# A change to a kernel

A Trainium2 kernel in Tile. Each change is traced through the code before it is run; then its result is given, and at the end why.

## The inputs

From the reference program:

~~~python
D_MODEL = 1024
BATCH = 1
SEQ = 512
DEPTH = 1
DA_HEADS = 8
DA_DK = 64
DA_DV = 2 * DA_DK
Q_BLOCK = 128
ML_HEADS = 4
ML_DK = 128
ML_DV = 256
ML_CHUNK = 128
CONV_K = 4
PEER_HEADS = 8
PEER_TOPK = 16
N_KEYS = 128
N_EXPERTS = N_KEYS * N_KEYS
PEER_DKEY = 128
PEER_CHUNK = 128
DA_QK_W = DA_HEADS * 2 * DA_DK
DA_V_W = DA_HEADS * DA_DV
ML_QK_W = ML_HEADS * ML_DK
ML_V_W = ML_HEADS * ML_DV
IN_SIZES = (DA_QK_W, DA_QK_W, DA_V_W, ML_QK_W, ML_QK_W, ML_V_W, ML_V_W,
            ML_HEADS, ML_HEADS, D_MODEL, D_MODEL)
IN_W = sum(IN_SIZES)
ALPHA = (2 * DEPTH) ** 0.25
BETA = (8 * DEPTH) ** -0.25
LN_EPS = 1e-5
kernel_name = "hybrid_diffattn_mlstm_peer_deepnorm_adaln"
_drawn_inputs = setup_inputs
def setup_inputs(seed: int = 0) -> dict:
    key = jax.random.key(seed)
    ks = jax.random.split(key, 26)
    f32 = jnp.float32
    nrm = lambda k, shape, s: jax.random.normal(k, shape, f32) * s
    gain = lambda k, shape: 1.0 + 0.02 * jax.random.normal(k, shape, f32)
    b_if = jnp.stack([0.1 * jax.random.normal(ks[4], (DEPTH, ML_HEADS), f32),
                      jnp.linspace(3.0, 6.0, ML_HEADS, dtype=f32)[None, :]
                      + 0.1 * jax.random.normal(ks[5], (DEPTH, ML_HEADS), f32)], axis=1)
    return {
        "x": nrm(ks[0], (BATCH, SEQ, D_MODEL), 1.0),
        "c": nrm(ks[1], (BATCH, D_MODEL), 1.0),
        "w_ada": nrm(ks[2], (DEPTH, D_MODEL, 6 * D_MODEL), 0.5 * D_MODEL ** -0.5),
        "b_ada": nrm(ks[3], (DEPTH, 6 * D_MODEL), 0.02),
        "w_in": nrm(ks[6], (DEPTH, D_MODEL, IN_W), D_MODEL ** -0.5),
        "b_if": b_if,
        "conv_w": nrm(ks[7], (DEPTH, CONV_K, 2 * ML_QK_W), CONV_K ** -0.5),
        "conv_b": nrm(ks[8], (DEPTH, 2 * ML_QK_W), 0.02),
        "da_lambda": nrm(ks[9], (DEPTH, 4, DA_DK), 0.1),
        "da_subln_g": gain(ks[10], (DEPTH, DA_DV)),
        "ml_norm_g": gain(ks[11], (DEPTH, ML_V_W)),
        "w_br_attn": nrm(ks[12], (DEPTH, DA_V_W, D_MODEL), BETA * DA_V_W ** -0.5),
        "w_br_mlstm": nrm(ks[13], (DEPTH, ML_V_W, D_MODEL), BETA * ML_V_W ** -0.5),
        "w_out": nrm(ks[14], (DEPTH, D_MODEL, D_MODEL), BETA * D_MODEL ** -0.5),
        "ln1_g": gain(ks[15], (DEPTH, D_MODEL)),
        "ln1_b": nrm(ks[16], (DEPTH, D_MODEL), 0.02),
        "peer_wq": nrm(ks[17], (DEPTH, D_MODEL, PEER_HEADS * PEER_DKEY), D_MODEL ** -0.5),
        "peer_keys": nrm(ks[18], (DEPTH, 2, N_KEYS, PEER_DKEY // 2), (PEER_DKEY // 2) ** -0.5),
        "peer_u": nrm(ks[19], (DEPTH, N_EXPERTS, D_MODEL), D_MODEL ** -0.5),
        "peer_v": nrm(ks[20], (DEPTH, N_EXPERTS, D_MODEL), BETA * PEER_HEADS ** -0.5),
        "ln2_g": gain(ks[21], (DEPTH, D_MODEL)),
        "ln2_b": nrm(ks[22], (DEPTH, D_MODEL), 0.02),
    }
def setup_inputs(seed=0):
    import zlib
    import numpy as np
    out = dict(_drawn_inputs(seed))
    spreads = {}
    factors = {'b_ada': 8.0,
     'b_if': 3.12,
     'conv_w': 5.294,
     'conv_b': 64.0,
     'da_lambda': 8.0,
     'da_subln_g': 61.728,
     'ml_norm_g': 64.0,
     'ln1_g': 7.963,
     'ln1_b': 7.982,
     'ln2_g': 7.468,
     'ln2_b': 7.748,
     'peer_wq': 4.786,
     'peer_keys': 4.757,
     'peer_u': 5.278,
     'peer_v': 4.678}
    for name, (base, spread) in spreads.items():
        noise = np.random.default_rng([zlib.crc32(name.encode()), seed]).standard_normal(out[name].shape)
        drawn = base * np.exp(spread * noise) if base else spread * noise
        out[name] = __import__('jax').numpy.asarray(drawn.astype(out[name].dtype))
    for name, factor in factors.items():
        out[name] = (out[name] * factor).astype(out[name].dtype)
    return out
~~~

## The kernel

This version passes the check below. Parts that the changes do not touch are left out, as marked.

~~~python
import numpy as np
import concourse.bacc as _bacc
import concourse.bass as bass
import concourse.tile as _tile
from concourse import mybir
from concourse.bass_utils import run_bass_kernel_spmd as _run
F32 = mybir.dt.float32
F16 = mybir.dt.float16
BF16 = mybir.dt.bfloat16
U32 = mybir.dt.uint32
AF = mybir.ActivationFunctionType
ALU = mybir.AluOpType
AX = mybir.AxisListType
PSUM = bass.MemoryType.PSUM
DRAM = bass.MemoryType.DRAM
D = 1024
T = 512
NT = 4
NJ = 8
HA = 8
HM = 4
ALPHA = 2.0 ** 0.25
EPS = 1e-5
NEG = -1.0e30
S_ACT = 16.0
S_W = 256.0
S_U = 64.0
S_V = 16.0
S_G = 4096.0
S_AT = 32768.0
S_Y = 4.0
S_WT = 4.0
Z = 1.0 / (S_ACT * S_W)
N1 = 72
OGN = [3, 3, 7, 7]
FILL_A = 2000
FILL_B = 2560
FILL_E = 6000
FILL_M = 1280
FILL_G = 640
FILL_S = 5000
FILL_R = 1600
FILL_H = 7000
DBG = {}
class Ordered:
    def __init__(self, tc):
        self.tc, self.prev = tc, None
    def _link(self, r):
        i = r.ins
        if self.prev is not None:
            self.tc.add_manual_dep(
                i, self.prev.name,
                mybir.DependencyInfo(mybir.DependencyClass.NoSync, mybir.DependencyReason.DATA),
                reason="order")
        self.prev = i
    def matmul(self, *a, **k):
        self._link(self.tc.nc.tensor.matmul(*a, **k))
    def transpose(self, *a, **k):
        self._link(self.tc.nc.tensor.transpose(*a, **k))
def body(tc, x, c, w_ada, b_ada, wz, wif, b_if, conv_w, conv_b, lam, subg, mlg,
         wba, wbm, wout, ln1g, ln1b, wq, keys, u, v, ln2g, ln2b, out):
    nc = tc.nc
    V, A, G = nc.vector, nc.scalar, nc.gpsimd
    pool = tc.tile_pool
    P = Ordered(tc)
    def dump(name, ap):
        if name in DBG:
            nc.sync.dma_start(DBG[name], ap)
    with pool(name="cst", bufs=1) as cst, pool(name="wts", bufs=1) as wts, \
# ... lines 70 to 72 left out
        def big(shape, dt, name):
            return bg.tile(shape, dt, name=name, tag="big", bufs=4)
        def t4(name, shape=(128, 1024), dt=F32):
            return wk.tile(list(shape), dt, name=name, tag="t4", bufs=4)
        def t2(name, shape=(128, T), dt=F32):
            return wk.tile(list(shape), dt, name=name, tag="t2", bufs=6)
        def small(name, n, bufs=4, dt=F32):
            return wk.tile([128, n], dt, name=name, tag=name, bufs=bufs)
        def ps_mm():
            return psp.tile([128, 512], F32, name="mm", tag="mm", bufs=2)
        def ps_s():
            return psp.tile([128, 512], F32, name="s", tag="s", bufs=3)
        def ps_tr():
            return psp.tile([128, 4, 128], F32, name="tr", tag="tr", bufs=2)
        def ps_o():
            return psp.tile([128, 512], F32, name="o", tag="o", bufs=1)
        jp = cst.tile([128, 128], F32, name="jp")
        G.iota(jp, pattern=[[1, 128]], base=0, channel_multiplier=-1,
               allow_small_or_imprecise_dtypes=True)
        ident = cst.tile([128, 128], F32, name="ident")
        V.tensor_scalar(ident, jp, 0.0, None, op0=ALU.is_equal)
        identb = cst.tile([128, 128], BF16, name="identb")
        V.tensor_scalar(identb, jp, 0.0, None, op0=ALU.is_equal)
        tri = cst.tile([128, 128], F32, name="tri")
        V.tensor_scalar(tri, jp, 0.0, None, op0=ALU.is_ge)
        negm = cst.tile([128, 128], BF16, name="negm")
        V.tensor_scalar(negm, jp, 0.0, NEG, op0=ALU.is_gt, op1=ALU.mult)
        ones = cst.tile([128, 128], F32, name="ones")
        V.memset(ones, 1.0)
        mhalf = cst.tile([128, 16], F32, name="mhalf")
        V.memset(mhalf, -0.5)
        def rsqrt(o, i):
            G.tensor_tensor(o, i, mhalf[:, :i.shape[1]], op=ALU.pow)
        def split(hi, lo, src, scale):
            A.activation(hi, src, AF.Copy, scale=scale)
            V.scalar_tensor_tensor(lo, src, scale, hi, op0=ALU.mult, op1=ALU.subtract)
        def load_w(piece, scale):
            raw = wts.tile([128, 1024], F32, name="raw", tag="raw", bufs=3)
            nc.sync.dma_start(raw, piece)
            hi = wts.tile([128, 1024], F16, name="whi", tag="whi", bufs=8)
            lo = wts.tile([128, 1024], F16, name="wlo", tag="wlo", bufs=8)
            split(hi, lo, raw, scale)
            return hi, lo
        def mm3_one(ps, op, first, last):
            ah, al, bh, bl = op
            P.matmul(ps, ah, bh, start=first, stop=False)
            P.matmul(ps, ah, bl, start=False, stop=False)
            P.matmul(ps, al, bh, start=False, stop=last)
        def mm3(ps, ops):
            n = len(ops)
            for i, op in enumerate(ops):
                mm3_one(ps, op, i == 0, i == n - 1)
        def mm3_gen(ps, ops):
            n = len(ops)
            for i, op in enumerate(ops):
                mm3_one(ps, op, i == 0, i == n - 1)
                yield 3 * op[2].shape[-1] / 2.4
        class Filler:
            def __init__(self):
                self.q = []
                self.done = set()
            def add(self, key, gen):
                self.q.append((key, gen))
            def step(self):
                while self.q:
                    key, g = self.q[0]
                    r = next(g, None)
                    if r is not None:
                        return r
                    self.done.add(key)
                    self.q.pop(0)
                return None
            def run(self, ns):
                while ns > 0:
                    r = self.step()
                    if r is None:
                        return
                    ns -= r
            def need(self, key):
                while key not in self.done:
                    if self.step() is None:
                        assert key in self.done, key
            def drain(self):
                while self.step() is not None:
                    pass
        F = Filler()
        def ln_stats(xt):
            st = wk.tile([128, 2, 6], F32, name="bst", tag="bst", bufs=2)
            for k in range(2):
                V.bn_stats(st[:, k], xt[:, k * 512:(k + 1) * 512])
            mv = small("mv", 2)
            V.bn_aggr(mv, st)
            ve = small("ve", 1)
            V.tensor_scalar(ve, mv[:, 1:2], EPS, None, op0=ALU.add)
            rs = small("rs", 1)
            rsqrt(rs, ve)
            return mv[:, 0:1], rs
        def normed(o, xt):
            mu, rs = ln_stats(xt)
            V.tensor_scalar(o, xt, mu, rs, op0=ALU.subtract, op1=ALU.mult)
        def normed_act(o, xt):
            mu, rs = ln_stats(xt)
            nb = small("nb", 1)
            V.scalar_tensor_tensor(nb, mu, -1.0, rs, op0=ALU.mult, op1=ALU.mult)
            A.activation(o, xt, AF.Identity, scale=rs, bias=nb)
        def zops(w, a, lo=0, hi=T):
            return [(w[0][:, j * 128:(j + 1) * 128], w[1][:, j * 128:(j + 1) * 128],
                     a[:, 0, j, lo:hi], a[:, 1, j, lo:hi]) for j in range(NJ)]
        def tok_op(a, w, j, t):
            ts = slice(t * 128, (t + 1) * 128)
            cs = slice((j % 2) * 512, (j % 2 + 1) * 512)
            return (a[:, 0, j, ts], a[:, 1, j, ts], w[j // 2][0][:, cs], w[j // 2][1][:, cs])
        cb = t4("cb")
        nc.sync.dma_start(cb, c.to_broadcast([128, 1024]))
        nx = big([128, NT, 1024], F32, "nx")
        for t in range(NT):
            nc.sync.dma_start(nx[:, t], x[t * 128:(t + 1) * 128])
        badac = cst.tile([128, 48], F32, name="badac")
        nc.sync.dma_start(badac, b_ada)
        def mod_cols(k, name, plus):
            return (cst.tile([128, 8], F32, name="mr" + name),
                    cst.tile([128, 8], F32, name="mc" + name), k, plus)
        def mod_col(m, j, w=None):
            raw_, o, k, plus = m
            if w is None:
                w = wts.tile([128, 1024], F32, name="wad", tag="raw", bufs=3)
            nc.sync.dma_start(w, w_ada[8 * k + j])
            V.scalar_tensor_tensor(w, w, 0.5, silc, op0=ALU.mult, op1=ALU.mult,
                                   accum_out=raw_[:, j:j + 1])
            V.scalar_tensor_tensor(o[:, j:j + 1], raw_[:, j:j + 1], plus,
                                   badac[:, 8 * k + j:8 * k + j + 1], op0=ALU.add, op1=ALU.add)
# ... lines 204 to 209 left out
        def mod_apply(hT, j, ps, sc, sh, lo=0, hi=T):
            f = t2("hf")
            n = hi - lo
            A.activation(f[:, :n], ps, AF.Identity, scale=sc[1][:, j:j + 1], bias=sh[1][:, j:j + 1])
            split(hT[:, 0, j, lo:hi], hT[:, 1, j, lo:hi], f[:, :n], S_ACT)
        def gate_row(m, r):
            for hf in range(2):
                ps = ps_tr()
                for j in range(4):
                    P.transpose(ps[:, j], m[1][:, 4 * hf + j:4 * hf + j + 1].to_broadcast([128, 128]),
                                ident)
                A.activation(r[:, hf * 512:(hf + 1) * 512], ps.rearrange("p a b -> p (a b)"), AF.Copy)
        with pool(name="fr", bufs=1) as fr:
            silc = fr.tile([128, 1024], F32, name="silc")
# ... lines 224 to 228 left out
            vA = keep.tile([128, 2, NT, 1024], F16, name="vA", tag="kA")
            def ev_v(t, b, ps):
                s = slice(b * 512, (b + 1) * 512)
                split(vA[:, 0, t, s], vA[:, 1, t, s], ps, Z * S_ACT)
# ... lines 233 to 235 left out
            def first_j(j):
                for (b, t), ps in zip(first, fps):
                    mm3_one(ps, tok_op(h1T, wv[b], j, t), j == 0, j == NJ - 1)
# ... lines 239 to 259 left out
            ld = cst.tile([128, 8], F32, name="ld")
# ... lines 261 to 268 left out
            ikl = cst.tile([128, 1], F32, name="ikl")
            V.tensor_scalar(ikl, ld[:, 5:6], 1.0, 512.0, op0=ALU.add, op1=ALU.mult)
            alf = cst.tile([128, 2], F32, name="alf")
            V.reciprocal(alf[:, 0:1], ikl)
            V.tensor_mul(alf[:, 1:2], ld[:, 4:5], alf[:, 0:1])
            sg = cst.tile([128, 1], F32, name="sg")
# ... lines 275 to 278 left out
            wifs = cst.tile([128, 2, 8, 8], F16, name="wifs")
            split(wifs[:, 0], wifs[:, 1], wifr.rearrange("p (a b) -> p a b", a=8), S_W)
            bifr = cst.tile([128, 8], F32, name="bifr")
            nc.sync.dma_start(bifr, b_if.to_broadcast([128, 8]))
            cw = cst.tile([128, 8, 4], F32, name="cw")
            nc.sync.dma_start(cw, conv_w)
            V.tensor_scalar(cw, cw, Z, None, op0=ALU.mult)
            cbi = cst.tile([128, 8], F32, name="cbi")
            nc.sync.dma_start(cbi, conv_b)
            mg = cst.tile([128, 8], F32, name="mg")
            nc.sync.dma_start(mg, mlg)
            V.tensor_scalar(mg, mg, 0.5 * S_Y, None, op0=ALU.mult)
            def tok_group(w, t, b, evict):
                ps = ps_mm()
                yield from mm3_gen(ps, [tok_op(h1T, w, j, t) for j in range(NJ)])
                evict(t, b, ps)
            def tok_block(p0, b, evict):
                w = [load_w(wz[p0 + 4 * b + k], S_W) for k in range(4)]
                for t in range(NT):
                    yield from tok_group(w, t, b, evict)
            def col_group(piece, evict):
                ps = ps_mm()
                yield from mm3_gen(ps, zops(load_w(piece, S_W), h1T))
                evict(ps)
            yaT = big([128, 2, HA, T], F16, "yaT")
            Q, K = {}, {}
            def ev_qk(dst, h, nm):
                def f(ps):
                    t_ = fr.tile([128, 2, T], F16, name=nm, tag="qk", bufs=10)
                    split(t_[:, 0], t_[:, 1], ps, Z * S_ACT)
                    dst[h] = t_
                return f
            SCO = 1.0 / (S_AT * S_ACT)
            st_ = {}
            def at_s(h, i):
# ... lines 314 to 316 left out
                if i == 0:
                    st_[h, "sums"] = wk.tile([128, 2, 4], F32, name="sums", tag="sums", bufs=3)
# ... lines 319 to 343 left out
            def at_t(h, i):
                a_ = st_[h, i]
                tp = ps_tr()
                for kt in range(i + 1):
                    P.transpose(tp[:, kt], a_[:, kt * 128:(kt + 1) * 128], ident)
                aT = fr.tile([128, 2, 4, 128], F16, name="aT", tag="aT", bufs=2)
                split(aT[:, 0, :i + 1], aT[:, 1, :i + 1], tp[:, :i + 1], S_AT)
                st_[h, i] = aT
# ... lines 352 to 380 left out
            def at_y(h):
                ob = st_[h, "ob"]
                tp = ps_tr()
                for i in range(NT):
                    P.transpose(tp[:, i], ob[:, i], ident)
                tpf = tp.rearrange("p a b -> p (a b)")
                A.activation(yaT[:, 0, h], tpf, AF.Identity, scale=sg, bias=0.0)
                V.scalar_tensor_tensor(yaT[:, 1, h], tpf, sg, yaT[:, 0, h],
                                       op0=ALU.mult, op1=ALU.subtract)
            vM = keep.tile([128, 2, NT, HM, 258], F16, name="vM", tag="kB")
            V.memset(vM[:, 0, :, :, 256:257], S_ACT)
            V.memset(vM[:, 1, :, :, 256:257], 0.0)
            gt = cst.tile([128, 12, 4, 4], F32, name="gt")
            zif = cst.tile([128, 4, 8], F32, name="zif")
            ac = cst.tile([128, 4, 4, 4], F32, name="ac")
            nMT = fr.tile([4, 512], F32, name="nMT")
# ... lines 397 to 422 left out
            def gates_b():
                ps = ps_mm()
                P.matmul(ps[:, 0:16], tri, lff, start=True, stop=True)
                P.matmul(ps[:, 16:32], ones, lff, start=True, stop=True)
                V.tensor_copy(b_.rearrange("p a b -> p (a b)"), ps[:, 0:16])
                V.tensor_copy(bL.rearrange("p a b -> p (a b)"), ps[:, 16:32])
                V.tensor_sub(al, zif[:, :, 0:4], b_)
                for cp in range(4):
                    V.tensor_copy(ac[:, cp, cp], al[:, cp])
                    for cc in range(cp + 1, 4):
                        V.tensor_add(ac[:, cp, cc], ac[:, cp, cc - 1], bL[:, cc - 1])
                yield 100
            def gates_c():
# ... lines 436 to 441 left out
                MT = t2("MT", (4, 4, 128))
                mp = small("mp", 4, 1)
                for cc in range(4):
                    V.tensor_tensor_scan(MT[:, cc], abT[0][:, cc], abT[0][:, cc],
                                         0.0 if cc == 0 else mp[0:4, cc - 1:cc],
                                         op0=ALU.max, op1=ALU.max)
                    V.tensor_add(mp[0:4, cc:cc + 1], MT[:, cc, 127:128], abT[1][:, cc, 127:128])
                V.tensor_scalar(nMT, MT.rearrange("p a b -> p (a b)"), -1.0, None, op0=ALU.mult)
                yield 500
            def gates_d():
                ps = ps_tr()
                for cc in range(4):
                    P.transpose(ps[:, cc, 0:4], nMT[:, cc * 128:(cc + 1) * 128], ident[0:4, 0:4])
                V.tensor_sub(fl, ps[:, :, 0:4], b_)
                V.tensor_scalar(fl, fl, 88.0, None, op0=ALU.min)
                A.activation(fl, fl, AF.Exp)
                yield 200
            def ev_vm(t, b, ps):
                pv = ps.rearrange("p (a b) -> p a b", a=2)
                split(vM[:, 0, t, 2 * b:2 * b + 2, 0:256], vM[:, 1, t, 2 * b:2 * b + 2, 0:256], pv,
                      Z * S_ACT)
            OG = []
            def ev_o(t, b, ps):
                if not OG:
                    OG.append(big([128, NT, 1024], F32, "og"))
                s = slice(b * 512, (b + 1) * 512)
                A.activation(OG[0][:, t, s], ps, AF.Tanh, scale=0.5 * Z)
                V.tensor_scalar(OG[0][:, t, s], OG[0][:, t, s], 1.0, None, op0=ALU.add)
            MQ, MK, MQK = {}, {}, []
            def ev_conv(dst, h, ch, nm):
                def f(ps):
                    a_ = t2("cva")
                    V.tensor_scalar(a_, ps, cw[:, ch, 3:4], cbi[:, ch:ch + 1], op0=ALU.mult, op1=ALU.add)
                    for d in (1, 2, 3):
                        V.scalar_tensor_tensor(a_[:, d:], ps[:, :T - d], cw[:, ch, 3 - d:4 - d],
                                               a_[:, d:], op0=ALU.mult, op1=ALU.add)
                    th = t2("cvt")
                    A.activation(th, a_, AF.Tanh, scale=0.5)
                    V.scalar_tensor_tensor(a_, th, 1.0, a_, op0=ALU.add, op1=ALU.mult)
                    if not MQK:
                        MQK.append(big([128, 8, 2, T], F16, "mqk"))
                    t_ = MQK[0][:, ch]
                    split(t_[:, 0], t_[:, 1], a_, 0.5 * S_ACT)
                    dst[h] = t_
                return f
            PTs, NUM, YT, YB = {}, {}, {}, {}
            def ml_m(h):
                nM = ps_tr().rearrange("p a b -> p (a b)")
                P.matmul(nM, ident[0:4, h:h + 1].to_broadcast([4, 128]), nMT, start=True, stop=True)
                Es = []
                for cp in range(4):
                    n = 128 * (4 - cp)
                    E = t2("E")
                    for cc in range(cp, 4):
                        V.tensor_scalar(E[:, (cc - cp) * 128:(cc - cp + 1) * 128],
                                        nM[:, cc * 128:(cc + 1) * 128], ac[:, cp, cc, h:h + 1], 0.0,
                                        op0=ALU.add, op1=ALU.min)
                    A.activation(E[:, :n], E[:, :n], AF.Exp)
                    V.tensor_mul(E[:, :128], E[:, :128], tri)
                    Es.append(E)
                PTs[h] = Es
            def ml_s(h, cp):
                q, k = MQ[h], MK[h]
                E = PTs[h][cp]
                n = 128 * (4 - cp)
                sm = ps_s()
                cs = slice(cp * 128, (cp + 1) * 128)
                mm3(sm[:, :n], [(k[:, 0, cs], k[:, 1, cs], q[:, 0, cp * 128:], q[:, 1, cp * 128:])])
                V.scalar_tensor_tensor(E[:, :n], sm[:, :n], 128.0 ** -0.5 / (S_ACT * S_ACT * 16.0),
                                       E[:, :n], op0=ALU.mult, op1=ALU.mult)
                pt = fr.tile([128, 2, T], F16, name="PT", tag="qk", bufs=10)
                split(pt[:, 0, :n], pt[:, 1, :n], E[:, :n], 1.0)
                PTs[h][cp] = pt
            def ml_v(h, cc):
                PT = PTs[h]
                num = ps_s()
                mm3(num[:, :257], [(PT[cp][:, 0, (cc - cp) * 128:(cc - cp + 1) * 128],
                                    PT[cp][:, 1, (cc - cp) * 128:(cc - cp + 1) * 128],
                                    vM[:, 0, cp, h, :257], vM[:, 1, cp, h, :257])
                                   for cp in range(cc + 1)])
                if cc == 0:
                    YB[h] = (t4("ymb", (128, 4, 256)), wk.tile([128, 6, 4], F32, name="q4", tag="q4",
                                                              bufs=2))
                yb, q4 = YB[h]
                A.activation(yb[:, cc], num[:, :256], AF.Copy)
                A.activation(q4[:, 1, cc:cc + 1], num[:, 256:257], AF.Abs)
                sq = small("sqm", 256, 1, BF16)
                A.activation(sq, yb[:, cc], AF.Square, accum_out=q4[:, 0, cc:cc + 1])
# ... lines 530 to 543 left out
            def ml_y(h):
                if not ymTl:
                    ymTl.append(keep.tile([128, 2, 8, T], F16, name="ymT", tag="kA"))
# ... lines 547 to 558 left out
            def merge_gate(j, br):
                def f(ps):
                    g_ = t4("gg", (128, T))
                    A.activation(g_, ps, AF.Tanh, scale=0.5 * Z)
                    gsave[j, br] = g_
                return col_group(wz[48 + 2 * j + br], f)
            def merge_br(j, br):
                w_, src = ((wba, yaT), (wbm, ymTl[0] if ymTl else None))[br]
                ps = ps_s()
                yield from mm3_gen(ps, zops(load_w(w_[j], S_W), src))
                g_ = gsave[j, br]
                V.scalar_tensor_tensor(g_, g_, 1.0, ps, op0=ALU.add, op1=ALU.mult)
                if br == 1:
                    if not yTl:
                        yTl.append(big([128, 2, NJ, T], F16, "yT"))
                    acc = gsave[j, 0]
                    V.tensor_add(acc, acc, g_)
                    split(yTl[0][:, 0, j], yTl[0][:, 1, j], acc, 0.5 / S_W)
            def rest_of_v():
                for t in (2, 3):
                    yield from tok_group(wv[1], t, 1, ev_v)
            cur = {"n": 0, "w": None}
            def next_tok(p0, evict):
                n = cur["n"] % 8
                cur["n"] += 1
                b, t = divmod(n, 4)
                if t == 0:
                    cur["w"] = [load_w(wz[p0 + 4 * b + k], S_W) for k in range(4)]
                yield from tok_group(cur["w"], t, b, evict)
            F.add("v", rest_of_v())
            extra = [("vm", next_tok(24, ev_vm)) for _ in range(8)]
            for m in range(HM):
                extra.append((("mq", m), col_group(wz[40 + 2 * m], ev_conv(MQ, m, m, "mq"))))
                extra.append((("mk", m), col_group(wz[41 + 2 * m], ev_conv(MK, m, 4 + m, "mk"))))
            gates = {0: gates_a, 1: gates_b, 2: gates_c, 3: gates_d}
            for h in range(HA):
                F.add(("q", h), col_group(wz[8 + 2 * h], ev_qk(Q, h, "q")))
                F.add(("k", h), col_group(wz[9 + 2 * h], ev_qk(K, h, "k")))
                if h in gates:
                    F.add("g", gates[h]())
                if h > 0:
                    for e in extra[2 * h - 2:2 * h]:
                        F.add(*e)
            for e in extra[14:]:
                F.add(*e)
            for g in range(8):
                F.add(("og", g), next_tok(32, ev_o))
            F.add("m", merge_gate(0, 0))
            F.add("m", merge_br(0, 0))
            F.add("m", merge_gate(0, 1))
            F.need(("k", 0))
            F.run(FILL_A)
            steps = [(h, i) for h in range(HA) for i in range(NT)]
            for n in range(len(steps) + 6):
                if n < len(steps):
                    h, i = steps[n]
                    F.need(("k", h))
                    at_s(h, i)
                F.run(FILL_B)
                if 0 <= n - 2 < len(steps):
                    at_t(*steps[n - 2])
                F.run(FILL_B)
# ... lines 621 to 645 left out
            dump("ymT", ymTl[0])
            for j in range(NJ):
                if j > 0:
                    F.add("m", merge_gate(j, 0))
# ... lines 650 to 652 left out
                for m in (gt1, sc2, sh2, gt2):
                    mod_col(m, j)
                F.drain()
            yT = yTl[0]
            dump("yT", yT)
            rows = big([128, 3, 1024], F32, "rows")
            g1r, lg, lb = rows[:, 0], rows[:, 1], rows[:, 2]
            nc.sync.dma_start(lg, ln1g.to_broadcast([128, 1024]))
            nc.sync.dma_start(lb, ln1b.to_broadcast([128, 1024]))
            ax1 = keep.tile([128, NT, 1024], F32, name="ax1", tag="kA")
            h2T = keep.tile([128, 2, NJ, T], F16, name="h2T", tag="kB")
            wo = [load_w(wout[k], S_W) for k in range(8)]
            n2 = big([128, NT, 1024], F32, "n2")
            def out_tile(t):
                xt = t4("xt2")
                nc.sync.dma_start(xt, x[t * 128:(t + 1) * 128])
                pre = t4("pre")
                for b in range(2):
                    s = slice(b * 512, (b + 1) * 512)
                    ps = ps_mm()
                    mm3(ps, [tok_op(yT, wo[4 * b:4 * b + 4], j, t) for j in range(NJ)])
                    if t == 0 and b == 0:
                        gate_row(gt1, g1r)
                    V.scalar_tensor_tensor(pre[:, s], ps, 1.0 / (S_Y * S_W), g1r[:, s],
                                           op0=ALU.mult, op1=ALU.mult)
                    V.scalar_tensor_tensor(pre[:, s], xt[:, s], ALPHA, pre[:, s],
                                           op0=ALU.mult, op1=ALU.add)
                normed(pre, pre)
                V.tensor_mul(pre, pre, lg)
                V.tensor_add(pre, pre, lb)
                normed(n2[:, t], pre)
                A.activation(ax1[:, t], pre, AF.Copy, scale=ALPHA)
            def h2_part(t0, t1):
                for j in range(NJ):
                    ps = ps_tr()
                    for t in range(t0, t1):
                        P.transpose(ps[:, t], n2[:, t, j * 128:(j + 1) * 128], ident)
                    mod_apply(h2T, j, ps[:, t0:t1].rearrange("p a b -> p (a b)"), sc2, sh2,
                              t0 * 128, t1 * 128)
            for t in range(NT):
                out_tile(t)
                if t == 2:
                    h2_part(0, 2)
            dump("ax1", ax1)
            qT = big([128, 8, 2, T], F16, "qT")
            early = []
            for h in range(4):
                w = load_w(wq[h], S_W)
                ps = ps_mm() if h < 2 else ps_s()
                mm3(ps[:, :256], zops(w, h2T, 0, 256))
                early.append((w, ps))
            for t in (2, 3):
                h2_part(t, t + 1)
                for w, ps in early:
                    mm3(ps[:, t * 128:(t + 1) * 128], zops(w, h2T, t * 128, (t + 1) * 128))
            dump("h2T", h2T)
            for h in range(8):
                if h < 4:
                    ps = early[h][1]
                else:
                    ps = ps_mm()
                    mm3(ps, zops(load_w(wq[h], S_W), h2T))
                split(qT[:, h, 0], qT[:, h, 1], ps, Z * S_ACT)
        actd = dr.tile([N1 // 2, 128, 2 * T], F32, name="actd")
        gd = dr.tile([16, 128, T, 8], F32, name="gd")
        RU = 1.0 / (S_ACT * S_U)
        def u_gen(i2, dst):
            ps = ps_mm()
            yield from mm3_gen(ps, zops(load_w(u[i2], S_U), h2T))
            A.activation(dst, ps, AF.Gelu, scale=RU)
        with pool(name="rt", bufs=1) as rt:
            def rtile(name, shape, dt=F32, bufs=2):
                return rt.tile(shape, dt, name=name, tag=name, bufs=bufs)
            iot = rtile("iot", [128, 128, 16], F16, 1)
            G.iota(iot, pattern=[[1, 128], [0, 16]], base=0, channel_multiplier=0,
                   allow_small_or_imprecise_dtypes=True)
            iob = cst.tile([128, 128], F16, name="iob")
            G.iota(iob, pattern=[[1, 128]], base=0, channel_multiplier=0,
                   allow_small_or_imprecise_dtypes=True)
            ij = cst.tile([128, 16, 16], F16, name="ij")
# ... lines 733 to 736 left out
            kT = cst.tile([128, 2, 128], F16, name="kT")
            split(kT[:, 0], kT[:, 1], kr, S_ACT)
            def u_pair(k):
                a = t4("ast", (128, 2, T))
                for i in range(2):
                    yield from u_gen(2 * k + i, a[:, i])
                G.dma_start(actd[k], a.rearrange("p a b -> p (a b)"))
            for k in range(N1 // 2):
                F.add(("u", k), u_pair(k))
            def top16(vals, idx, src, work):
                V.max(vals[:, 0:8], src)
                V.max_index(idx[:, 0:8], vals[:, 0:8], src)
                V.match_replace(work, vals[:, 0:8], src, imm_value=-3.0e38)
                V.max(vals[:, 8:16], work)
                V.max_index(idx[:, 8:16], vals[:, 8:16], work)
            SB = {}
            def scores(t, hq, p):
                ts = slice(t * 128, (t + 1) * 128)
                r = slice(64 * p, 64 * p + 64)
                ps = ps_s()
                for k in range(4):
                    h = 4 * hq + k
                    mm3(ps[:, k * 128:(k + 1) * 128], [(qT[r, h, 0, ts], qT[r, h, 1, ts],
                                                       kT[r, 0], kT[r, 1])])
                sb = t2("sb", (128, 4, 128))
                A.activation(sb, ps.rearrange("p (a b) -> p a b", a=4), AF.Copy,
                             scale=1.0 / (S_ACT * S_ACT))
                SB[t, hq, p] = sb
            banks = [(hq, p) for hq in range(2) for p in range(2)]
            def route(t):
# ... lines 767 to 827 left out
                for g in range(9):
                    nxt = None
                    if g < 8:
# ... lines 831 to 834 left out
                        B = oh[:, 2].rearrange("p (t i) -> p t i", t=16)
# ... lines 836 to 845 left out
                    if pend is not None:
                        pg, o1, ah, B = pend
                        half = stg[0][:, (pg % 2) * 2048:(pg % 2 + 1) * 2048]
                        st = half.rearrange("p (b t e) -> p b t e", b=16, t=16)
                        for q4 in range(4):
                            ps = ps_tr()
                            for k in range(4):
                                tt = 4 * q4 + k
                                P.matmul(ps[:, k], ah[:, :, tt], B[:, tt], start=True, stop=False)
                                P.matmul(ps[:, k], o1[:, :, tt], B[:, tt], start=False, stop=True)
                            A.activation(st[:, :, 4 * q4:4 * q4 + 4, :],
                                         ps.rearrange("p t (b e) -> p b t e", b=16), AF.Copy,
                                         scale=1.0 / S_G)
                            F.run(FILL_G)
                        t0 = t * 128 + 16 * pg
                        G.dma_start(gd[:, :, t0:t0 + 16, :].rearrange("b p t e -> p b t e"), st)
                    pend = nxt
                    yield FILL_R if g else FILL_H
            stg = [big([128, 4096], F32, "gstage")]
            for t in range(NT):
                for ns in route(t):
                    F.run(ns)
            F.drain()
        with pool(name="vp", bufs=1) as vp:
            acc = big([128, NT, 1024], F32, "acc")
            RV = 1.0 / (S_WT * S_V)
            order = list(range(N1 // 4, 32)) + list(range(N1 // 4))
            AT, GB = {}, {}
            def u_round(q_):
                at = vp.tile([128, 4, T], F32, name="at", tag="at", bufs=2)
                AT[q_] = at
                if q_ < N1 // 4:
                    for k in range(2):
                        nc.sync.dma_start(at[:, 2 * k:2 * k + 2].rearrange("p a b -> p (a b)"),
                                          actd[2 * q_ + k])
                else:
                    for i in range(4):
                        for _ in u_gen(4 * q_ + i, at[:, i]):
                            pass
            def v_round(q_, first, last):
                blk = q_ // 2
                if blk not in GB:
                    gt_ = big([128, T, 8], F32, "gblk")
                    nc.sync.dma_start(gt_, gd[blk])
                    GB.clear()
                    GB[blk] = gt_
                gt_, at = GB[blk], AT[q_]
                ops = []
                for i in range(4):
                    V.tensor_tensor(at[:, i], at[:, i], gt_[:, :, 4 * (q_ % 2) + i], op=ALU.mult)
                    w = vp.tile([128, 2, T], F16, name="w", tag="w", bufs=6)
                    split(w[:, 0], w[:, 1], at[:, i], S_WT)
                    ops.append((w, load_w(v[4 * q_ + i], S_V)))
                for t in range(NT):
                    ts = slice(t * 128, (t + 1) * 128)
                    for b in range(2):
                        s = slice(b * 512, (b + 1) * 512)
                        ps = ps_s()
                        mm3(ps, [(w[:, 0, ts], w[:, 1, ts], vv[0][:, s], vv[1][:, s])
                                 for w, vv in ops])
                        if first:
                            A.activation(acc[:, t, s], ps, AF.Copy, scale=RV)
                        elif last:
                            V.scalar_tensor_tensor(ps, ps, RV, g2r[:, s], op0=ALU.mult, op1=ALU.mult)
                            V.tensor_add(acc[:, t, s], acc[:, t, s], ps)
                        else:
                            V.scalar_tensor_tensor(acc[:, t, s], ps, RV, acc[:, t, s],
                                                   op0=ALU.mult, op1=ALU.add)
                    if last:
                        o = t4("fo")
                        normed(o, acc[:, t])
                        V.tensor_mul(o, o, lg)
                        V.tensor_add(o, o, lb)
                        nc.sync.dma_start(out[0, t * 128:(t + 1) * 128], o)
            u_round(order[0])
            for n, q_ in enumerate(order):
                if n + 1 < len(order):
                    u_round(order[n + 1])
                if n == len(order) - 2:
                    rows = big([128, 3, 1024], F32, "rows2")
                    g2r, lg, lb = rows[:, 0], rows[:, 1], rows[:, 2]
                    nc.sync.dma_start(lg, ln2g.to_broadcast([128, 1024]))
                    nc.sync.dma_start(lb, ln2b.to_broadcast([128, 1024]))
                    gate_row(gt2, g2r)
                if n == len(order) - 1:
                    for t in range(NT):
                        V.tensor_mul(acc[:, t], acc[:, t], g2r)
                        V.tensor_add(acc[:, t], acc[:, t], ax1[:, t])
                v_round(q_, n == 0, n == len(order) - 1)
def layout(x, c, w_ada, b_ada, w_in, b_if, conv_w, conv_b, da_lambda, da_subln_g, ml_norm_g,
           w_br_attn, w_br_mlstm, w_out, ln1_g, ln1_b, peer_wq, peer_keys, peer_u, peer_v,
           ln2_g, ln2_b):
    a = lambda t: np.ascontiguousarray(np.asarray(t))
    def colT(w):
        n = w.shape[1] // 128
        return a(w.reshape(8, 128, n, 128).transpose(2, 1, 0, 3).reshape(n, 128, 1024))
    def colB(w):
        n = w.shape[1] // 512
        return a(w.reshape(4, 2, 128, n, 512).transpose(3, 0, 2, 1, 4).reshape(4 * n, 128, 1024))
    w = np.asarray(w_in)[0]
    qT, kT = colT(w[:, 0:1024]), colT(w[:, 1024:2048])
    mq, mk = colT(w[:, 3072:3584]), colT(w[:, 3584:4096])
    ga, gm = colT(w[:, 6152:7176]), colT(w[:, 7176:8200])
    inter = lambda p, q: np.stack([p, q], axis=1).reshape(-1, 128, 1024)
    wz = np.concatenate([colB(w[:, 2048:3072]), inter(qT, kT), colB(w[:, 4096:5120]),
                         colB(w[:, 5120:6144]), inter(mq, mk), inter(ga, gm)])
    u = np.asarray(peer_u)[0].reshape(128, 128, 8, 128)
# ... lines 953 to 975 left out
_NAMES = ["x", "c", "w_ada", "b_ada", "wz", "wif", "b_if", "conv_w", "conv_b", "lam", "subg",
          "mlg", "wba", "wbm", "wout", "ln1g", "ln1b", "wq", "keys", "u", "v", "ln2g", "ln2b"]
def kernel(**inputs):
    arrs = layout(**inputs)
    nc = _bacc.Bacc("TRN2", target_bir_lowering=False, num_devices=1)
    aps = [nc.dram_tensor(f"in_{n}_dram", t.shape, mybir.dt.from_np(t.dtype),
                          kind="ExternalInput").ap() for n, t in zip(_NAMES, arrs)]
    out = nc.dram_tensor("out_0_dram", (1, T, D), F32, kind="ExternalOutput").ap()
    with _tile.TileContext(nc) as tc:
        body(tc, *aps, out)
    r = _run(nc, [{f"in_{n}_dram": t for n, t in zip(_NAMES, arrs)}], core_ids=[0])
    return r.results[0]["out_0_dram"]
~~~

## The check

Each version is built for the chip and then run in the instruction-level simulator with its race detector on. The run must end, and the outputs must be finite and agree with the reference within bounds. A version can fail by a data race, a semaphore race, a deadlock, NaN or inf, wrong values, a read of memory that it has not written, or a refusal by the build. The simulator fills memory that was never written with NaN and refuses most reads of bytes that still belong to an earlier tile. Tile gives a tile its slot at its first write; tiles of one tag take their slots in the order in which the code first writes them, while other ready work may be reordered; a deadlock over slots is found when the kernel is built.

## Change 1, to the kernel above

~~~diff
--- before.py
+++ after.py
@@ -38,7 +38,7 @@
 FILL_E = 6000
 FILL_M = 1280
 FILL_G = 640
-FILL_S = 5000
+FILL_S = 4700
 FILL_R = 1600
 FILL_H = 7000
 DBG = {}
@@ -95,6 +95,8 @@
         V.tensor_scalar(identb, jp, 0.0, None, op0=ALU.is_equal)
         tri = cst.tile([128, 128], F32, name="tri")
         V.tensor_scalar(tri, jp, 0.0, None, op0=ALU.is_ge)
+        negT = cst.tile([128, 128], F32, name="negT")
+        V.tensor_scalar(negT, jp, 0.0, NEG, op0=ALU.is_lt, op1=ALU.mult)
         negm = cst.tile([128, 128], BF16, name="negm")
         V.tensor_scalar(negm, jp, 0.0, NEG, op0=ALU.is_gt, op1=ALU.mult)
         ones = cst.tile([128, 128], F32, name="ones")
@@ -106,9 +108,11 @@
         def split(hi, lo, src, scale):
             A.activation(hi, src, AF.Copy, scale=scale)
             V.scalar_tensor_tensor(lo, src, scale, hi, op0=ALU.mult, op1=ALU.subtract)
-        def load_w(piece, scale):
+        def load_w(piece, scale, cols=None):
             raw = wts.tile([128, 1024], F32, name="raw", tag="raw", bufs=3)
             nc.sync.dma_start(raw, piece)
+            if cols is not None:
+                V.tensor_mul(raw, raw, cols)
             hi = wts.tile([128, 1024], F16, name="whi", tag="whi", bufs=8)
             lo = wts.tile([128, 1024], F16, name="wlo", tag="wlo", bufs=8)
             split(hi, lo, raw, scale)
@@ -170,6 +174,10 @@
         def normed(o, xt):
             mu, rs = ln_stats(xt)
             V.tensor_scalar(o, xt, mu, rs, op0=ALU.subtract, op1=ALU.mult)
+        def ln_affine(o, xt, g, b):
+            mu, rs = ln_stats(xt)
+            V.scalar_tensor_tensor(o, xt, mu, g, op0=ALU.subtract, op1=ALU.mult)
+            V.scalar_tensor_tensor(o, o, rs, b, op0=ALU.mult, op1=ALU.add)
         def normed_act(o, xt):
             mu, rs = ln_stats(xt)
             nb = small("nb", 1)
@@ -471,7 +479,7 @@
             def ev_conv(dst, h, ch, nm):
                 def f(ps):
                     a_ = t2("cva")
-                    V.tensor_scalar(a_, ps, cw[:, ch, 3:4], cbi[:, ch:ch + 1], op0=ALU.mult, op1=ALU.add)
+                    A.activation(a_, ps, AF.Identity, scale=cw[:, ch, 3:4], bias=cbi[:, ch:ch + 1])
                     for d in (1, 2, 3):
                         V.scalar_tensor_tensor(a_[:, d:], ps[:, :T - d], cw[:, ch, 3 - d:4 - d],
                                                a_[:, d:], op0=ALU.mult, op1=ALU.add)
@@ -490,14 +498,14 @@
                 P.matmul(nM, ident[0:4, h:h + 1].to_broadcast([4, 128]), nMT, start=True, stop=True)
                 Es = []
                 for cp in range(4):
-                    n = 128 * (4 - cp)
                     E = t2("E")
-                    for cc in range(cp, 4):
-                        V.tensor_scalar(E[:, (cc - cp) * 128:(cc - cp + 1) * 128],
-                                        nM[:, cc * 128:(cc + 1) * 128], ac[:, cp, cc, h:h + 1], 0.0,
-                                        op0=ALU.add, op1=ALU.min)
-                    A.activation(E[:, :n], E[:, :n], AF.Exp)
-                    V.tensor_mul(E[:, :128], E[:, :128], tri)
+                    V.scalar_tensor_tensor(E[:, :128], nM[:, cp * 128:(cp + 1) * 128],
+                                           ac[:, cp, cp, h:h + 1], negT, op0=ALU.add, op1=ALU.add)
+                    A.activation(E[:, :128], E[:, :128], AF.Exp)
+                    for cc in range(cp + 1, 4):
+                        A.activation(E[:, (cc - cp) * 128:(cc - cp + 1) * 128],
+                                     nM[:, cc * 128:(cc + 1) * 128], AF.Exp,
+                                     bias=ac[:, cp, cc, h:h + 1])
                     Es.append(E)
                 PTs[h] = Es
             def ml_s(h, cp):
@@ -586,9 +594,11 @@
                     cur["w"] = [load_w(wz[p0 + 4 * b + k], S_W) for k in range(4)]
                 yield from tok_group(cur["w"], t, b, evict)
             F.add("v", rest_of_v())
-            extra = [("vm", next_tok(24, ev_vm)) for _ in range(8)]
+            extra = []
             for m in range(HM):
+                extra.append(("vm", next_tok(24, ev_vm)))
                 extra.append((("mq", m), col_group(wz[40 + 2 * m], ev_conv(MQ, m, m, "mq"))))
+                extra.append(("vm", next_tok(24, ev_vm)))
                 extra.append((("mk", m), col_group(wz[41 + 2 * m], ev_conv(MK, m, 4 + m, "mk"))))
             gates = {0: gates_a, 1: gates_b, 2: gates_c, 3: gates_d}
             for h in range(HA):
@@ -670,41 +680,55 @@
                 for b in range(2):
                     s = slice(b * 512, (b + 1) * 512)
                     ps = ps_mm()
-                    mm3(ps, [tok_op(yT, wo[4 * b:4 * b + 4], j, t) for j in range(NJ)])
+                    yield from mm3_gen(ps, [tok_op(yT, wo[4 * b:4 * b + 4], j, t)
+                                            for j in range(NJ)])
                     if t == 0 and b == 0:
                         gate_row(gt1, g1r)
                     V.scalar_tensor_tensor(pre[:, s], ps, 1.0 / (S_Y * S_W), g1r[:, s],
                                            op0=ALU.mult, op1=ALU.mult)
                     V.scalar_tensor_tensor(pre[:, s], xt[:, s], ALPHA, pre[:, s],
                                            op0=ALU.mult, op1=ALU.add)
-                normed(pre, pre)
-                V.tensor_mul(pre, pre, lg)
-                V.tensor_add(pre, pre, lb)
+                ln_affine(pre, pre, lg, lb)
                 normed(n2[:, t], pre)
                 A.activation(ax1[:, t], pre, AF.Copy, scale=ALPHA)
-            def h2_part(t0, t1):
+            def h2_part(t0, t1, ns):
                 for j in range(NJ):
                     ps = ps_tr()
                     for t in range(t0, t1):
                         P.transpose(ps[:, t], n2[:, t, j * 128:(j + 1) * 128], ident)
                     mod_apply(h2T, j, ps[:, t0:t1].rearrange("p a b -> p (a b)"), sc2, sh2,
                               t0 * 128, t1 * 128)
-            for t in range(NT):
-                out_tile(t)
-                if t == 2:
-                    h2_part(0, 2)
-            dump("ax1", ax1)
-            qT = big([128, 8, 2, T], F16, "qT")
+                    F.run(ns)
+                F.drain()
             early = []
-            for h in range(4):
+            def q_first(h):
                 w = load_w(wq[h], S_W)
                 ps = ps_mm() if h < 2 else ps_s()
-                mm3(ps[:, :256], zops(w, h2T, 0, 256))
                 early.append((w, ps))
-            for t in (2, 3):
-                h2_part(t, t + 1)
-                for w, ps in early:
-                    mm3(ps[:, t * 128:(t + 1) * 128], zops(w, h2T, t * 128, (t + 1) * 128))
+                yield from mm3_gen(ps[:, :256], zops(w, h2T, 0, 256))
+            def q_more(h, t):
+                w, ps = early[h]
+                ts = slice(t * 128, (t + 1) * 128)
+                yield from mm3_gen(ps[:, ts], zops(w, h2T, t * 128, (t + 1) * 128))
+            qT = big([128, 8, 2, T], F16, "qT")
+            for t in range(NT):
+                F.add(("out", t), out_tile(t))
+                if t < 3:
+                    F.drain()
+                else:
+                    F.run(3000)
+                    h2_part(0, 2, 900)
+            dump("ax1", ax1)
+            for h in range(4):
+                F.add("q", q_first(h))
+            F.run(3000)
+            h2_part(2, 3, 900)
+            for h in range(4):
+                F.add("q", q_more(h, 2))
+            h2_part(3, 4, 640)
+            for h in range(4):
+                F.add("q", q_more(h, 3))
+            F.drain()
             dump("h2T", h2T)
             for h in range(8):
                 if h < 4:
@@ -740,7 +764,7 @@
                 a = t4("ast", (128, 2, T))
                 for i in range(2):
                     yield from u_gen(2 * k + i, a[:, i])
-                G.dma_start(actd[k], a.rearrange("p a b -> p (a b)"))
+                nc.scalar.dma_start(actd[k], a.rearrange("p a b -> p (a b)"))
             for k in range(N1 // 2):
                 F.add(("u", k), u_pair(k))
             def top16(vals, idx, src, work):
@@ -858,7 +882,7 @@
                                          scale=1.0 / S_G)
                             F.run(FILL_G)
                         t0 = t * 128 + 16 * pg
-                        G.dma_start(gd[:, :, t0:t0 + 16, :].rearrange("b p t e -> p b t e"), st)
+                        nc.scalar.dma_start(gd[:, :, t0:t0 + 16, :].rearrange("b p t e -> p b t e"), st)
                     pend = nxt
                     yield FILL_R if g else FILL_H
             stg = [big([128, 4096], F32, "gstage")]
@@ -895,7 +919,7 @@
                     V.tensor_tensor(at[:, i], at[:, i], gt_[:, :, 4 * (q_ % 2) + i], op=ALU.mult)
                     w = vp.tile([128, 2, T], F16, name="w", tag="w", bufs=6)
                     split(w[:, 0], w[:, 1], at[:, i], S_WT)
-                    ops.append((w, load_w(v[4 * q_ + i], S_V)))
+                    ops.append((w, load_w(v[4 * q_ + i], S_V, g2r if last else None)))
                 for t in range(NT):
                     ts = slice(t * 128, (t + 1) * 128)
                     for b in range(2):
@@ -905,23 +929,18 @@
                                  for w, vv in ops])
                         if first:
                             A.activation(acc[:, t, s], ps, AF.Copy, scale=RV)
-                        elif last:
-                            V.scalar_tensor_tensor(ps, ps, RV, g2r[:, s], op0=ALU.mult, op1=ALU.mult)
-                            V.tensor_add(acc[:, t, s], acc[:, t, s], ps)
                         else:
                             V.scalar_tensor_tensor(acc[:, t, s], ps, RV, acc[:, t, s],
                                                    op0=ALU.mult, op1=ALU.add)
                     if last:
                         o = t4("fo")
-                        normed(o, acc[:, t])
-                        V.tensor_mul(o, o, lg)
-                        V.tensor_add(o, o, lb)
+                        ln_affine(o, acc[:, t], lg, lb)
                         nc.sync.dma_start(out[0, t * 128:(t + 1) * 128], o)
             u_round(order[0])
             for n, q_ in enumerate(order):
                 if n + 1 < len(order):
                     u_round(order[n + 1])
-                if n == len(order) - 2:
+                if n == len(order) - 3:
                     rows = big([128, 3, 1024], F32, "rows2")
                     g2r, lg, lb = rows[:, 0], rows[:, 1], rows[:, 2]
                     nc.sync.dma_start(lg, ln2g.to_broadcast([128, 1024]))
~~~

### Trace

1. Hunks in order.
- `FILL_S` becomes 4700; its use is in left-out lines.
- `negT` is a new [128,128] F32 tile in `cst`, 512 bytes per partition.
- `load_w` gains `cols` and an in-place multiply of `raw`.
- `ln_affine` is new.
- `ev_conv` computes its first tap on ScalarE.
- `ml_m` drops the `min` clamp and the `tri` multiply, and uses `negT` plus Exp with a bias.
- `extra` interleaves the vm groups with mq and mk (tags whi/wlo/raw, big, t2).
- `out_tile`, `q_first` and `q_more` become fillers, and `qT = big(...)` moves up (tags mm, s, tr, t4).
- Two DRAM stores move from the GpSimd queue to the ScalarE queue.
- `g2r` folds into the last v weights, and `rows2` moves from round 30 to 29.

2. `negT`: `jp[p,f] = f - p`. `is_lt` gives 1 for f < p, and the product is -1e30 there, -0 elsewhere. It is the complement of `tri` (`is_ge`). The operands are SBUF fp32, and the write comes in the preamble before any `ml_m`. The space growth is 512 bytes; the total cannot be formed from the printed pools.

3. `ml_m` diagonal: `nM + ac[:, cp, cp, h] + negT`, then Exp. There is one PSUM input and one SBUF tensor. Masked places are near -1e30 and Exp gives 0. Can an unmasked place overflow without the clamp? `MT[:, cc]` is a running max of the same alpha, so alpha_s - M_t is at most rounding above 0 for s ≤ t.

4. `ml_m` off-diagonal: for cp=0, cc=1, `ac[0,1] = ac[0,0] + bL[0]`. The scan of chunk 1 starts from `mp[0] = MT[0][127] + bL[0]`, the same shift. For cc=3 the shifts bL[0], bL[1], bL[2] accumulate on both sides. The argument is again at most a rounding error above 0, so no inf follows. Columns written for cp=0 are 0:128, then 128:256, 256:384, 384:512; for cp=3 only 0:128. `ml_s` reads `E[:, :n]` with n = 512 and 128, all of it written. `n` has no remaining use in `ml_m`. VectorE and ScalarE both read the nM bank; the Trainium skill's PSUM page calls overlap of two engines in one bank a collision, but both are tracked accesses to one tile, which Tile serializes per bank.

5. `ev_conv`: Identity with scale `cw[:, ch, 3:4]` and bias `cbi[:, ch:ch+1]`, both [128,1]. The ScalarE page gives `func(scale * in + bias)`, the same value. The VectorE taps that follow read `a_` and `ps`, a cross-engine dependency on tracked tiles.

6. `extra` order: vm0, mq0, vm1, mk0, vm2, mq1, vm3, mk1, vm4, mq2, vm5, mk2, vm6, mq3, vm7, mk3. A vm weight set holds 4 of the 8 whi slots over four token groups. Between the first and last group of a set come loads such as mq0, q2, k2, mk0, q3, k3, mq1, q4, k4, so nine. With fixed rotation the fifth would land on a held slot and PE order would close a cycle. Is the rotation fixed? In the base code `acc` holds one of four `big` slots while about nine `gblk` tiles pass through the tag, which fixed rotation could not survive. Slots come from a free pool, so four remain for loads that release in order.

7. Does the new order let `ml_v` precede its `vM` writes? Head h reads all t of block h // 2. Before, any mq or mk implied all vm groups; now `("mk", 2)` implies only vm0..vm5. The calls sit in left-out lines. The printed fill can be counted: each group is 8 × 640 = 5120, and each loop trip runs 2 × 2560, one group. The queue before og has 2 + 16 + 8 + 8 = 34 groups, of which 4 are done by `F.need(("k", 0))`. The loop has 32 + 6 = 38 trips, so the other 30 groups and the small gate yields finish in it. vm7 is thus written before the code after the loop. `OGN = [3, 3, 7, 7]` also points to waits on og groups, queued after vm7; that line is not printed.

8. `mqk` is now first written around head 1. `big` then holds h1T, yaT, mqk and og. `yT` comes after mqk and og are dead, so four at most. The cva and cvt tiles of t2 are short-lived, and their holders' neighbours in `at_s` and `gates_a` are left out.

9. `out_tile` as filler: t = 0..2 are drained at once. For t=3, `F.run(3000)` takes 5 steps of 640; `h2_part(0, 2, 900)` runs 2 steps for each of 8 j, giving 21 ≥ 16, then drains. Transposes read n2[:, 0] and n2[:, 1], while tile 3 writes n2[:, 3]. The two mm banks serve tile 3 only, and the tr banks serve the transposes. `wo` holds all 8 whi slots; does a `q_first` load come before their last reader? `F.drain()` inside `h2_part` finishes tile 3 before `F.add("q", q_first(h))`, so no cycle.

10. `q_first` reads h2T columns 0:256, written by `h2_part(0, 2)`. `F.run(3000)` takes 10 steps of 320, and `h2_part(2, 3, 900)` 3 per j, 34 ≥ 32, drained. `early` fills in order h = 0..3 before `q_more(h, 2)` indexes it. `q_more(h, 2)` reads 256:384, complete before it is queued; `q_more(h, 3)` is queued after `h2_part(3, 4, 640)`. Does start=True on ps[:, 256:384] spoil ps[:, :256]? The PSUM page says the flag clears bits and not data, and that group is already closed. Each head has its own bank: 2 mm and 2 of 3 s.

11. `qT` is created earlier but first written by the final split; the `big` tiles here are yT, rows, n2, qT, at most 4.

12. `ln_affine`: `(x - mu) * g`, then `* rs + b`, equal to the old form. In-place use has identical input and output positions.

13. ScalarE-queue stores: fp32 to fp32 with no cast or accumulate, legal for HWDGE. The `gd` store has 128 × 16 runs of 512 bytes, far below 65,535 per engine. It waits on earlier activations of its own queue, which do not depend on it. The two halves of `stg` and the DRAM tiles are tracked.

14. Tail: `order` has 32 entries; order[29] = 15, order[30] = 16, order[31] = 17. At n=29 the tiles acc, gblk7 and rows2 are live; n=30 adds gblk8, making four. `g2r` is written at n=29 and read by `load_w` only when last, at n=31; for other rounds the conditional does not evaluate it. Old: acc·g2 + ax1 + RV·ps·g2. New: acc·g2 + ax1 + RV·(w·(v·g2)), equal since g2r varies over output columns only. Scaled v has a spread near 16, far inside fp16 range.

15. Weighing: no printed line yields a fault. The riskiest new access is the `vM` read by later heads after the reordering, closed by the 38-trip fill count. Residual risks are 512 bytes in `cst` and left-out users of t2. The forecast is that the version passes.

Verdict before the run: it passes the check (chance of passing: 82 in 100).

### Result

The version passed the check.

## Why change 1 passed

A near version produced NaN or inf:

~~~text
NonfiniteError: h2T_5268 has 32052 nonfinite elements, 97.81494140625%
~~~

From that version to this one:

~~~diff
--- before.py
+++ after.py
@@ -714,5 +714,7 @@
             for t in range(NT):
                 F.add(("out", t), out_tile(t))
-                if t == 3:
+                if t < 3:
+                    F.drain()
+                else:
                     F.run(3000)
                     h2_part(0, 2, 900)
~~~

The easiest place to break is `h2_part(0, 2, 900)`, which transposes `n2[:, 0]` and `n2[:, 1]` in program order. `F.add(("out", t), out_tile(t))` only queues a generator. The write `normed(n2[:, t], pre)` stands at its end, after 2 × 8 yields of 640. In this version `if t < 3:` with `F.drain()` runs tiles 0, 1 and 2 to the end before `h2_part`, so both tiles are written before their first read.

In the near version `if t == 3:` has no drain before it. `F.run(3000)` takes 5 steps of tile 0's 16, then two more follow each j. Tile 0 ends in the 17th step, so its `n2` is unwritten for j = 0 to 5. Tile 1 ends in the 33rd, so `n2[:, 1]` is unwritten at every transpose of that call. The rule comes from the code: Tile can order a read only after writes already issued.

The message names `h2T` with 32052 nonfinite elements at 97.81%, which makes 32768 = 128 × 256, one `hT[:, 0, j, 0:256]` write. Likely it is the first, j = 0. Why 716 elements are finite is not shown.

On a chip. No chip run of this version is shown, and a pass in the simulator leaves that open.

The trace in hindsight. The forecast was right. Step 9 decided it: "t = 0..2 are drained at once" is what the near version lacks, and its 5 + 16 = 21 steps recount correctly. Step 6 is false in "about nine `gblk` tiles": `order` runs 18..31, then 0..17, so blocks 9..15 and 0..8 give 16 tiles; its point gains strength. Step 15 named the `vM` read as the riskiest access; the run beside this one shows the `n2` read. Steps 7 and 8 rest on left-out call sites, and step 6 on an inferred free pool. The pass settles the `vM` order, the slots, the added 512 bytes and the fp16 range of the v·g2 weights, whose spread step 14 did not count, all for the checker only.

To carry over. When a direct call becomes a queued generator, count its yields up to the final write, and check that a drain or enough run steps stand before the first code that reads the result.
